# A change to a kernel

A Trainium2 kernel in raw Bass. Each change is traced through the code before it is run; then its result is given, and at the end why.

## The inputs

From the reference program:

~~~python
D_MODEL = 1024
BATCH = 1
SEQ = 512
DEPTH = 2
N_BRANCHES = 4
BRANCH_WIDTH = D_MODEL // 2
D_FF = 2816
ROPE_THETA = 10000.0
NORM_EPS = 1e-6
M2_HEAD_DIM = 64
M2_HEADS = BRANCH_WIDTH // M2_HEAD_DIM
M2_GROUPS = 2
M2_STATE = 64
M2_CONV = 4
M2_CHUNK = 128
M2_CONV_DIM = BRANCH_WIDTH + 2 * M2_GROUPS * M2_STATE
M2_IN = BRANCH_WIDTH + M2_CONV_DIM + M2_HEADS
S5_GROUP = 16
S5_GROUPS = BRANCH_WIDTH // S5_GROUP
S5_STATE = 64
S5_IN = BRANCH_WIDTH
DSA_HEAD_DIM = 64
DSA_HEADS = BRANCH_WIDTH // DSA_HEAD_DIM
DSA_IDX_HEADS = 4
DSA_IDX_DIM = 64
DSA_TOPK = 256
DSA_QBLOCK = 128
DSA_IN = 3 * BRANCH_WIDTH + DSA_IDX_HEADS * DSA_IDX_DIM + DSA_IDX_DIM + DSA_IDX_HEADS
HG_HEADS = 4
HG_KDIM = 128
HG_VDIM = BRANCH_WIDTH // HG_HEADS
HG_CHUNK = 32
HG_IN = 2 * HG_HEADS * HG_KDIM + 2 * BRANCH_WIDTH
D_IN = M2_IN + S5_IN + DSA_IN + HG_IN
IN_SPLITS = [M2_IN, M2_IN + S5_IN, M2_IN + S5_IN + DSA_IN]
kernel_name = "hybrid_gated_ssd_s5_dsa_hgrn2_macaron"
~~~

The reference program's inputs, by name, type and shape:

~~~text
x: float32 [1, 512, 1024]
positions: int32 [1, 512]
ffn1_norm: float32 [2, 1024]
ffn1_w1: float32 [2, 1024, 2816]
ffn1_w3: float32 [2, 1024, 2816]
ffn1_w2: float32 [2, 2816, 1024]
mix_norm: float32 [2, 1024]
w_in: float32 [2, 1024, 5708]
w_gate: float32 [2, 1024, 4096]
w_branch: float32 [2, 4, 512, 1024]
w_out: float32 [2, 1024, 1024]
m2_conv_w: float32 [2, 4, 768]
m2_conv_b: float32 [2, 768]
m2_dt_bias: float32 [2, 8]
m2_a_log: float32 [2, 8]
m2_d: float32 [2, 8]
m2_norm: float32 [2, 512]
s5_lam_re: float32 [2, 32, 64]
s5_lam_im: float32 [2, 32, 64]
s5_b_re: float32 [2, 32, 64, 16]
s5_b_im: float32 [2, 32, 64, 16]
s5_c_re: float32 [2, 32, 16, 64]
s5_c_im: float32 [2, 32, 16, 64]
s5_d: float32 [2, 512]
s5_log_dt: float32 [2, 32]
s5_w_glu: float32 [2, 512, 1024]
dsa_q_norm: float32 [2, 64]
dsa_k_norm: float32 [2, 64]
hg_gamma: float32 [2, 512]
hg_norm: float32 [2, 512]
ffn2_norm: float32 [2, 1024]
ffn2_w1: float32 [2, 1024, 2816]
ffn2_w3: float32 [2, 1024, 2816]
ffn2_w2: float32 [2, 2816, 1024]
~~~

## The kernel

This version passes the check below. Parts that the changes do not touch are left out, as marked.

~~~python
import math
import numpy as np
import concourse.bass as bass
from concourse import mybir
from contextlib import ExitStack
DEPTH, SEQ, DM, DFF = 2, 512, 1024, 2816
BW = DM // 2
P = 128
KT = DM // P
NB = SEQ // P
BT = BW // P
EPS = 1e-6
# ... lines 13 to 27 left out
FFN_LOTS = 2 * FF_TILES + KT * len(THIRDS)
ORDER = (1, 2, 0, 3)
TURN = {g: i for i, g in enumerate(ORDER)}
# ... lines 31 to 36 left out
def script():
# ... lines 38 to 88 left out
    for h in range(4):
        ahead = [[("hg_gates", h + 1, phase)] if h < 3 else [] for phase in range(3)]
# ... lines 91 to 105 left out
        elif step[0] in ("glu", "out"):
            lots.append(step)
        elif step[0] in ("gate", "branch"):
# ... lines 109 to 111 left out
MIX_LOTS = len(MIX)
NLOT = 2 * FFN_LOTS + MIX_LOTS
# ... lines 114 to 125 left out
LOT_AT = {MIX[_i]: MIX0 + _i for _i in range(MIX_LOTS)}
def out_at(kind, i, half=0):
    return OUT0[LOT_AT[(kind, i)]] + half
PAR_SIZES = dict(ffn1_norm=8, mix_norm=8, ffn2_norm=8, conv_w=24, conv_b=6, dt_bias=8, a_log=8, m2_d=4,
                 m2_norm=4, lam_re=16, lam_im=16, log_dt=16, s5_d=4, q_norm=1, k_norm=1, q_norm_s=1, k_norm_s=1, hg_norm=4)
PAR_AT, NPAR = {}, 0
# ... lines 132 to 136 left out
CON_AT, NCON = {}, 0
for _name, _n in CON_SIZES.items():
    CON_AT[_name] = NCON
# ... lines 140 to 144 left out
X_AT, H_AT, RING_AT = 0, 8, 24
MERGED_AT, YHL_AT, ARENA_AT = 48, 56, 64
CON_OFF = 97 * TILE + 96
def trunk(nc, x_in, positions, w_lots, par_in, s5_in, con_in, gamma_in, out, s5_taps, s5_ud):
    f32, f32r, i32, u32 = mybir.dt.float32, mybir.dt.float32r, mybir.dt.int32, mybir.dt.uint32
    ALU, ACT, AX = mybir.AluOpType, mybir.ActivationFunctionType, mybir.AxisListType
    MUL, ADD, SUB = ALU.mult, ALU.add, ALU.subtract
    AFT = ACT
    ctx = ExitStack()
    with ctx:
        def at(name, shape, dt, tile, byte=0):
            return nc.alloc_sbuf_tensor_at(name, shape, dt, offset=BASE + tile * TILE + byte)
        BASE = -(-nc.sbuf_base // 32) * 32
        x = at("x", [P, KT, SEQ], f32, X_AT)
        h_hi = at("h_hi", [P, KT, SEQ], f32r, H_AT)
        h_lo = at("h_lo", [P, KT, SEQ], f32r, H_AT + 8)
# ... lines 161 to 166 stand in the diff
        con = at("con", [P, NCON], f32, 0, CON_OFF)
        par_off = CON_OFF + -(-4 * NCON // 32) * 32
        par = at("par", [P, NPAR], f32, 0, par_off)
# ... lines 170 to 183 left out
        def PC(name, i):
            return PR(name, i, i + 1)
        ident, ones = C("ident"), C("upper", P, 2 * P)
# ... lines 187 to 190 left out
        A, M, Y = ARENA_AT, MERGED_AT, YHL_AT
# ... lines 192 to 194 left out
        gated = at("gated", [P, 2, SEQ], f32, A + 2)
# ... lines 196 to 262 left out
        hv = at("hv", [P, NB, BW], f32, A + 12)
        hg = at("hg", [P, 4, SEQ], f32, A + 16)
# ... lines 265 to 276 stand in the diff
            sq_used sq_sums rstd_ready h_hi_done h_done silu_done gated_done g_hi_done g_done""".split()
        MIXED = """normed_ready h_step mg_hi_done mg_done s5_in s5_step s5_args s5_powers s5_phase s5_rot
# ... lines 279 to 281 left out
            da_ln da_rms da_shifted da_rope da_rot_done da_rel da_relu da_score da_logit da_max da_exp da_rec da_prob
            da_pt_psum da_pt_ready da_pv da_o_done m2_dtb m2_abs m2_dt_ready m2_acs m2_acs_sum m2_acs_hi m2_acs_lo m2_sel m2_acs_turn
# ... lines 284 to 291 stand in the diff
        first, last = S[MIXED[0]].num, S[MIXED[-1]].num
        assert last - first == len(MIXED) - 1
# ... lines 294 to 297 left out
        OUT = Outputs()
        IN_SLOT = [[sum((n + l * NLOT) % 4 == s for l in range(layer) for n in range(NLOT)) for s in range(4)]
                   for layer in range(DEPTH)]
        def out_at(kind, i, half=0):
# ... lines 302 to 313 left out
        def wait_out(eng, t):
            eng.wait_ge(S["out_done"], t + 1)
        def wait_taken(eng, t):
# ... lines 317 to 327 stand in the diff
        def split_lo(eng, n0, it=0):
            if isinstance(it, int) and n0 >= NLOT and OUT.layer == DEPTH - 1:
                return
            s = slot(n0)
            eng.wait_ge(S["hi_done"], 4 * it + (n0 + 1 + OUT.layer * NLOT))
            eng.tensor_tensor(w_lo[:, s], raw[:, s], w_hi[:, s].bitcast(f32), SUB).then_inc(S["lo_done"], 1)
        GAIN = ("ffn1_norm", "mix_norm", "ffn2_norm", "ffn1_norm")
        H_RAW = (0, KT, 3 * KT, 4 * KT)
        def y_bank(f, e):
            return bank[4 + 2 * f + e][:, :].rearrange("p (j t o) -> p j t o", t=S5_Q, o=16)
# ... lines 338 to 347 stand in the diff
            def __init__(self, eng, sem):
                self.eng, self.sem, self.n = eng, sem, 0
# ... lines 350 to 353 left out
            def need(self, n):
                self.eng.wait_ge(self.sem, n)
        @block.tensor
        def _(pe):
            def gemm(n0, it, xh, xl, nk, k0=0, t0=None, ready=None):
                s, t0 = slot(n0), OUT[n0] if t0 is None else t0
                begin(n0, it, t0)
                for k in range(nk):
                    if ready is not None:
                        pe.wait_ge(S[ready[0]], ready[1] + k + 1)
                    m = passes(bank[t0 % 4], s, k0 + k, xh, xl, k, nk)
# ... lines 365 to 371 stand in the diff
                pe.matmul(b[:, :], w_hi[:, s, kw], xl[:, k], start=False, stop=False)
                return pe.matmul(b[:, :], w_lo[:, s, kw], xh[:, k], start=False, stop=(k == nk - 1))
            def gemm_first(n0, xh, xl, ready, base):
                for n in (n0, n0 + 1):
                    begin(n, 0, OUT[n])
                for k in range(KT):
                    pe.wait_ge(S[ready], base + k + 1)
                    for n in (n0, n0 + 1):
                        m = passes(bank[OUT[n] % 4], slot(n), k, xh, xl, k, KT)
                        if k == KT - 1:
                            m.then_inc(S["out_done"], 1)
            def gemm_tokens(n0, cols, lots=1):
                s, w = slot(n0), P * lots
                pe.wait_ge(S["lo_done"], LOT(n0 + lots))
                per = NB // lots
                for b in range(NB):
# ... lines 388 to 391 left out
                    tok = slice(P * b, P * (b + 1))
# ... lines 393 to 397 left out
                    if b % per == per - 1:
                        m.then_inc(S["out_done"], 1)
            def norm_sums(r):
                if OUT.layer == r == 0:
                    pe.wait_ge(S["c_ones"], 16)
                pe.wait_ge(S["sq_used"], KT * (R(r) + 1))
                if r == 1:
                    pe.wait_ge(S["s5_w_done"], len(S5_W_TURNS[0]))
                pe.matmul(bank[6][:, :], ones, sq_sum[:, :], start=True, stop=True).then_inc(S["sq_sums"], 1)
            def ffn(which, nb):
                n, g0 = nb, G(which)
                for th, J in enumerate(THIRDS):
                    if th == 0:
                        start = OUT.layer == which == 0
                        if start:
                            first_lots()
# ... lines 414 to 427 stand in the diff
                    n, g0 = n + 2 * J, g0 + J
# ... lines 429 to 440 stand in the diff
                        for j in range(2):
                            begin(n + j, 0, OUT[n + j])
                        for k in range(J):
                            pe.wait_ge(S["g_done"], g0 - J + k + 1)
                            for j in range(2):
                                m = passes(bank[OUT[n + j] % 4], slot(n + j), k, g_hi, g_lo, k, J)
                                if k == J - 1:
                                    m.then_inc(S["out_done"], 1)
                        for j in (2, 3):
                            gemm(n + j, 0, g_hi, g_lo, J)
                    with pe.Fori(1 if early else 0, 2) as it:
                        for j in range(4):
                            gemm(n + j, it, g_hi, g_lo, J, ready=("g_done", g0 - J) if j == 0 else None)
# ... lines 454 to 497 stand in the diff
                o, tok, s = bank[t % 4][:, 0:2 * P], slice(2 * P * half, 2 * P * (half + 1)), slot(n)
                for k in range(J):
                    pe.matmul(o, w_hi[:, s, k], g_hi[:, k, tok], start=(k == 0), stop=False)
# ... lines 501 to 513 stand in the diff
                    q, jt = st % 4, st // 4
                    for c in range(2):
# ... lines 516 to 520 left out
            def quad(kind, i):
                n0 = LOT_AT[(kind, i)]
                def part(j, k):
                    return passes(bank[(OUT[n0] + j) % 4], slot(n0 + j), k, h_hi, h_lo, k, KT)
# ... lines 525 to 534 left out
                for j in range(4):
# ... lines 536 to 538 left out
                    part(j, KT - 1).then_inc(S["out_done"], 1)
# ... lines 540 to 733 left out
            def m2_prep(phase):
# ... lines 735 to 747 left out
                for j in ((0,), (1,), (2, 3))[phase - 3]:
                    at_ = P * 2 if j == 3 else 0
# ... lines 750 to 853 left out
                         m2_square=m2_square)
# ... lines 855 to 861 stand in the diff
                    pe.wait_ge(S["mix_clear"], 1)
                ffn(0, 0)
                pe.wait_ge(S["c_rest"], 16)
                mixing()
# ... lines 866 to 896 stand in the diff
                    with sp.Fori(first, to) as it:
                        for n in range(4):
                            sp.wait_ge(S["lo_done"], it * 4 + LOT(n - 3))
                            sp.dma_start(raw[:, slot(n)].rearrange("p k m -> p (k m)"),
                                         w_lots[layer * NLOT + it * 4 + n]).then_inc(S["raw_in%d" % slot(n)], 16)
                def lot_after(n):
                    sp.wait_ge(S["lo_done"], LOT(n - 3))
                    load_lot(layer, n)
                def halves_across(g):
                    wait_taken(sp, out_at("qk"[g], 3))
# ... lines 907 to 910 left out
                if layer:
                    sp.wait_ge(S["lo_done"], LOT(4))
                    sp.wait_ge(S["mix_clear"], 1)
                ring(1, 3)
                if layer == 0:
                    sp.dma_start(con[:, upper:freq], con_in[:, upper:freq]).then_inc(S["c_rest"], 16)
# ... lines 917 to 921 left out
                sp.wait_ge(S["s5_tap_d"], 4)
                taps = s5_taps.rearrange("i (j g) c -> g i j c", g=8)
                for g in range(8):
                    sp.dma_start(taps[g], s5_tap[16 * g:16 * g + 16]).then_inc(S["s5_tap_out"], 16)
                ring(MIX0 // 4, MIX0 // 4 + 2)
                sp.wait_ge(S["s5_tap_out"], 16 * 8)
                sp.wait_ge(S["out_done"], OUT[MIX0])
# ... lines 929 to 932 left out
                for i in range(4):
                    wait_taken(sp, out_at("u", i))
                    sp.dma_start(s5_ud[P * i:P * (i + 1)], s5_uc[:, i]).then_inc(S["s5_u_out"], 16)
                next_lot = MIX0 // 4 * 4 + 8
                sp.wait_ge(S["s5_u_out"], 16 * 4)
                u_by_step = s5_ud.rearrange("(g i) t c -> t i g c", i=16)
                for t in range(S5_Q):
                    if t % 4 == 0:
                        lot_after(next_lot + t // 4)
                    sp.dma_start(s5_u[16 * t:16 * t + 16], u_by_step[t]).then_inc(S["s5_u_in"], 16)
# ... lines 943 to 948 left out
                sp.wait_ge(S["s5_y"], 2)
# ... lines 950 to 952 left out
                sp.wait_ge(S["da_rope"], 4)
# ... lines 954 to 957 left out
                sp.wait_ge(S["h_done"], H(H_RAW[2] + KT))
                if layer < DEPTH - 1:
                    load_par(layer + 1)
                ring(turn, NLOT // 4)
                for n in range(NLOT // 4 * 4, NLOT):
                    lot_after(n)
# ... lines 964 to 978 stand in the diff
                split_lo(pool, LOT_AT[(kind, i)] + 4)
            seq = Order(pool, S["pool_seq"])
# ... lines 981 to 1014 left out
            def mixing():
                pool.wait_ge(S["lo_done"], LOT(MIX0 + 4))
                for step in SCRIPT:
# ... lines 1018 to 1022 left out
                    elif step[0] == "quad":
                        pool.wait_ge(S["lo_done"], LOT(LOT_AT[step[1:]] + 5))
# ... lines 1025 to 1030 left out
            for layer in range(DEPTH):
# ... lines 1032 to 1034 left out
                if layer < DEPTH - 1:
                    pool.wait_ge(S["g_done"], G(1) + 1)
                    pool.sem_clear(range(first, last + 1))
                    pool.sem_inc(S["mix_clear"], 1)
        @block.scalar
        def _(act):
# ... lines 1041 to 1043 left out
            def tile_of(r, i, t):
# ... lines 1045 to 1047 left out
                act.activation(h_hi[:, i], x[:, i], AFT.Copy, scale=PC(GAIN[r], i)).then_inc(S["h_hi_done"], 1)
# ... lines 1049 to 1051 left out
            def square(r, i):
                if KT * R(r) + i >= 2:
                    act.wait_ge(S["sq_used"], KT * R(r) + i - 1)
                act.activation(sq[:, i % 2], x[:, i], AFT.Square).then_inc(S["sq_done"], 1)
            def rstd_of(r):
                act.wait_ge(S["sq_sums"], R(r + 1))
                chain(act.activation(rstd[:, :], bank[6][:, :], AFT.Ln, scale=1.0 / DM, bias=epsc[:, :]))
                act.activation(rstd[:, :], rstd[:, :], AFT.Exp, scale=-0.5).then_inc(S["rstd_ready"], 1)
            def ffn(which, nb):
# ... lines 1061 to 1078 stand in the diff
                    if first:
                        up(0, ahead=True)
                    with act.Fori(1 if first else 0, J // 2) as it:
                        up(it)
                    n, g0 = n + 2 * J, g0 + J
                    if which == 0:
                        s5_prepare(2 * th)
                        if OUT.layer == th == 0:
                            trig()
                    if th == len(THIRDS) - 1:
# ... lines 1089 to 1095 stand in the diff
                            tile_of(2 * which + 1, j, (OUT[n + j], 0))
                    else:
                        with act.Fori(0, 2) as it:
                            for j in range(4):
                                split_hi(act, n + j + 4, it)
# ... lines 1101 to 1115 stand in the diff
                act.activation(rope_cos[:, :], ang[:, 1], AFT.Sin, scale=-1.0, bias=half_pi[:, :]) \
                   .then_inc(S["p_trig"], 1)
                act.wait_ge(S["p_gam1"], 1)
                act.activation(gtmp[:, 1], gtmp[:, 0], AFT.Exp).then_inc(S["p_trig"], 1)
            def s5_prepare(phase):
# ... lines 1121 to 1124 left out
                elif phase == 1:
# ... lines 1126 to 1129 left out
                    act.activation(pw(3), pw(1), AFT.Sin, scale=2 * PI).then_inc(S["s5_powers"], 1)
                    act.activation(pw(2), pw(2), AFT.Sin, scale=-2 * PI, bias=half_pi[:, :]).then_inc(S["s5_powers"], 1)
                elif phase == 2:
                    act.wait_ge(S["s5_phase"], 1)
                    chain(act.activation(s5_cos[:, :, :], s5_sin[:, :, :], AFT.Abs))
                    act.activation(s5_sin[:, :, :], s5_sin[:, :, :], AFT.Sin, scale=2 * PI).then_inc(S["s5_rot"], 1)
# ... lines 1136 to 1203 left out
            def gate(g, i):
                n = LOT_AT[("gate%d" % g, i)]
                t, done = OUT[n], KT * TURN[g] + i
# ... lines 1207 to 1301 left out
            def scale(u):
# ... lines 1303 to 1415 left out
            def hg_head(h, phase):
# ... lines 1417 to 1420 left out
                elif phase == 2:
                    act.wait_ge(S["hg_op"], h + 1)
                    for j in range(NB):
                        act.activation(he[:, h % 2, 3, P * j:P * (j + 1)], bank[7][:, P * j:P * (j + 1)], AFT.Square,
                                       scale=P ** -0.5, accum_out=hst[:, h % 2, 0, j:j + 1]).then_inc(S["hg_sq"], 1)
                    act.wait_ge(S["hg_sq"], NB * (h + 1))
                    chain(act.activation(hst[:, h % 2, 1], hst[:, h % 2, 0], AFT.Ln, bias=epsc[:, :]))
                    act.activation(hst[:, h % 2, 1], hst[:, h % 2, 1], AFT.Exp, scale=-0.5).then_inc(S["hg_rms"], 1)
# ... lines 1429 to 1448 left out
            for layer in range(DEPTH):
                OUT.layer = layer
# ... lines 1451 to 1471 stand in the diff
                ffn(1, FFN2_0)
        @block.vector
        def _(dve):
# ... lines 1475 to 1479 left out
            def add_square(r, i):
                V.wait_ge(S["sq_done"], KT * R(r) + i + 1)
                if i == 0:
                    if R(r):
                        V.wait_ge(S["sq_sums"], R(r))
                    V.tensor_copy(sq_sum[:, :], sq[:, 0]).then_inc(S["sq_used"], 1)
                else:
                    V.wait_ge(S["sq_used"], KT * R(r) + i)
                    V.tensor_tensor(sq_sum[:, :], sq_sum[:, :], sq[:, i % 2], ADD).then_inc(S["sq_used"], 1)
            def low(r, i):
                V.wait_ge(S["h_hi_done"], H(H_RAW[r] + i + 1))
                V.scalar_tensor_tensor(h_lo[:, i], x[:, i], PC(GAIN[r], i), h_hi[:, i].bitcast(f32), MUL, SUB) \
                 .then_inc(S["h_done"], 1)
# ... lines 1493 to 1495 left out
            def normalise_h():
                V.wait_ge(S["rstd_ready"], R(2))
                def rest(i):
                    V.wait_ge(S["h_hi_done"], H(2 * KT + i + 1))
# ... lines 1500 to 1520 left out
                rest(KT - 1)
            def ffn(which, nb):
# ... lines 1523 to 1535 stand in the diff
                            V.wait_ge(S["silu_done"], it * 2 + (g0 + q + 1))
                            V.tensor_tensor(gated[:, q], gated[:, q], silu_a[:, q], MUL).then_inc(S["gated_done"], 1)
                            split_lo(V, nbb + 4, it)
# ... lines 1539 to 1544 stand in the diff
                        if OUT.layer == th == 0:
                            angles()
                    def down(j, it):
                        t = OUT[n + j]
                        V.wait_ge(S["out_done"], it * 4 + (t + 1))
# ... lines 1550 to 1552 left out
                    if th == len(THIRDS) - 1:
# ... lines 1554 to 1559 left out
                        if final:
                            for half in range(2):
                                t, tok = OUT[n + KT - 1] + half, slice(2 * P * half, 2 * P * (half + 1))
# ... lines 1563 to 1571 stand in the diff
                                split_lo(V, n + j + 4, it)
                                down(j, it)
                        if which == 0:
# ... lines 1575 to 1591 left out
            def out_start(phase):
                for i in (range(KT - 2), range(KT - 2, KT))[phase]:
                    V.wait_ge(S["merge_used"], KT * (len(ORDER) - 1) + i + 1)
                    V.wait_ge(S["mg_hi_done"], i + 1)
                    TT(mg_lo[:, i], merged[:, i], mg_hi[:, i].bitcast(f32), SUB).then_inc(S["mg_done"], 1)
# ... lines 1597 to 1617 left out
            def s5_prepare(phase):
# ... lines 1619 to 1633 left out
                elif phase == 1:
                    wide = [P, S5_TILES, S5_CH]
                    turns = C("tvec").unsqueeze(1).broadcast_to(wide)
# ... lines 1637 to 1839 left out
            def m2_prep(phase):
# ... lines 1841 to 1845 left out
                for j in ((0,), (1,), (2, 3))[phase - 3] if phase > 2 else ():
                    for g in range(2):
                        V.wait_ge(S["m2_cbp"], 8 if j > 1 else 2 * j + g + 1)
                        w, at_ = SEQ - P * j, P * 2 if j == 3 else 0
# ... lines 1850 to 1974 left out
            def mixing(layer):
# ... lines 1976 to 1991 stand in the diff
                pdo(V.tensor_scalar(ang[:, 1], ang[:, 1], -ROUND, None, ADD))
                c1 = 6.28125
                c2 = float(np.float32(2 * PI - c1))
# ... lines 1995 to 1997 left out
                V.tensor_scalar(ang[:, 0], ang[:, 0], float(np.float32(3.1415925)), -float(np.float32(3.1415925)), ALU.min, ALU.max) \
# ... lines 1999 to 2005 stand in the diff
                for l in range(DEPTH):
                    ins = V.tensor_tensor(gtmp[:, 0, l], gam[:, l], gtmp[:, 2, 0], SUB)
                    if l < DEPTH - 1:
                        pdo(ins)
                ins.then_inc(S["p_gam1"], 1)
                V.wait_ge(S["p_trig"], 3)
# ... lines 2012 to 2019 left out
            for layer in range(DEPTH):
                OUT.layer = layer
# ... lines 2022 to 2036 stand in the diff
                V.wait_ge(S["lo_done"], LOT(FFN2_0 + 4))
                ffn(1, FFN2_0)
def kernel(**inputs):
# ... lines 2040 to 2052 left out
        for J in THIRDS:
# ... lines 2054 to 2076 left out
    parts["glu"] = _np.concatenate([w[:, 0:4], w[:, 4:8]], 3)
    parts["out"] = lots(a["w_out"])
# ... lines 2079 to 2084 stand in the diff
        return _np.repeat(v[:, None, :], P, 1)
    par = dict(ffn1_norm=cols(a["ffn1_norm"]), mix_norm=cols(a["mix_norm"]), ffn2_norm=cols(a["ffn2_norm"]),
               conv_w=_np.concatenate([cols(a["m2_conv_w"][:, k]) for k in range(4)], 2), conv_b=cols(a["m2_conv_b"]),
# ... lines 2088 to 2094 left out
    par = _np.concatenate([par[k] for k in PAR_SIZES], 2)
# ... lines 2096 to 2104 left out
    con = _np.zeros((P, NCON), _np.float32)
# ... lines 2106 to 2117 left out
    put("powers", _np.concatenate([r[:S5_Q + 1], r[S5_Q - 1::-1], 0 * r[:24 - S5_POW]])[None, :])
    put("cmask", _np.where(r[None, :] <= r[:, None], 0.0, NEG))
# ... lines 2120 to 2135 stand in the diff
~~~

## The check

Each version is built for the chip and then run in the instruction-level simulator with its race detector on. The run must end, and the outputs must be finite and agree with the reference within bounds. A version can fail by a data race, a semaphore race, a deadlock, NaN or inf, wrong values, a read of memory that it has not written, or a refusal by the build. The simulator fills memory that was never written with NaN and refuses most reads of bytes that still belong to an earlier tile.

## Change 1, to the kernel above

~~~diff
--- before.py
+++ after.py
@@ -161,6 +161,9 @@
         raw = at("raw", [P, 4, 8, P], f32, RING_AT)
         w_hi = at("w_hi", [P, 4, 8, P], f32r, RING_AT + 8)
         w_lo = at("w_lo", [P, 4, 8, P], f32r, RING_AT + 16)
+        raw_k = at("raw_k", [P, KT, 4, P], f32, RING_AT)
+        w_hi_k = at("w_hi_k", [P, KT, 4, P], f32r, RING_AT + 8)
+        w_lo_k = at("w_lo_k", [P, KT, 4, P], f32r, RING_AT + 16)
         merged = at("merged", [P, KT, SEQ], f32, MERGED_AT)
         y_hi = at("y_hi", [P, BT, SEQ], f32r, YHL_AT)
         y_lo = at("y_lo", [P, BT, SEQ], f32r, YHL_AT + 4)
@@ -265,12 +268,10 @@
         he = at("he", [P, 2, 4, SEQ], f32, A + 20)
         hatt = at("hatt", [P, NB, P], f32, A + 28)
         hS = at("hS", [P, NCH, P], f32, A + 29)
-        x_nat = at("x_nat", [P, NB, DM], f32, ARENA_AT)
         pos_i = at("pos_i", [P, SEQ], i32, ARENA_AT + 16)
         ang = at("ang", [P, 4, SEQ], f32, ARENA_AT + 17)
         gam = at("gam", [P, DEPTH, 4], f32, ARENA_AT + 21)
         gtmp = at("gtmp", [P, 6, DEPTH, 4], f32, ARENA_AT + 22)
-        o_nat = at("o_nat", [P, NB, DM], f32, ARENA_AT)
         banks = nc.alloc_psum_tensor("bank", [P, 8, SEQ], f32)
         bank = [banks[:, i] for i in range(8)]
         STREAM = """raw_in0 raw_in1 raw_in2 raw_in3 hi_done lo_done out_done free0 free1 free2 free3 par_in sq_done
@@ -284,8 +285,8 @@
             m2_acs_done m2_ct m2_xdt_done m2_conv m2_silu m2_cbp m2_cb_done m2_acb m2_seg m2_decay m2_m m2_yp m2_y m2_sq
             m2_ms m2_sum m2_rms m2_yn hg_e hg_fg hg_lf hg_cum hg_ec hg_ke hg_ket hg_ken hg_attp hg_att hg_upd hg_updu hg_turn
             hg_op hg_o hg_ex hg_sq hg_rms hg_yn hg_lc hg_el""".split()
-        ONCE = """act_seq dve_seq pool_seq mix_clear c_con c_ones c_rest c_freq c_x0 c_x1 c_x2 c_x3 c_pos c_gam p_x p_xt
-            p_ang p_trig p_gam1 p_seq e_x e_o e_od e_out""".split()
+        ONCE = """act_seq dve_seq pool_seq mix_clear c_ones c_rest c_pos c_x0 c_x1 c_x2 c_x3 c_x4 c_x5 c_x6 c_x7 c_w0
+            p_hi p_lo p_step p_ang p_trig p_gam1 p_seq e_out""".split()
         S = {}
         for name in MIXED + STREAM + ONCE:
             S[name] = ctx.enter_context(nc.semaphore(name))
@@ -317,11 +318,11 @@
             t0, it = t if isinstance(t, tuple) else (t, 0)
             if isinstance(t, tuple) or t >= 0:
                 eng.wait_ge(S["free%d" % (t0 % 4)], it + (t0 // 4 + 1))
-        def split_hi(act, n0, it=0):
+        def split_hi(act, n0, it=0, taken=False):
             if isinstance(it, int) and n0 >= NLOT and OUT.layer == DEPTH - 1:
                 return
             s = slot(n0)
-            if n0 >= 4:
+            if n0 >= 4 and not taken:
                 act.wait_ge(S["out_done"], USED_AT[n0 - 4] + 4 * it + OUT.layer * OUT0[NLOT])
             act.wait_ge(S["raw_in%d" % s], 16 * (it + (n0 // 4 + 1 + IN_SLOT[OUT.layer][s])))
             act.activation(w_hi[:, s], raw[:, s], AFT.Copy).then_inc(S["hi_done"], 1)
@@ -338,10 +339,13 @@
         def y_columns(f, e):
             y = s5_y2[:, :, P * f:P * (f + 1)].rearrange("p t (j e o) -> p e j t o", e=2, o=16)
             return y[:, e]
+        def first_hi(eng, k):
+            if k % 2:
+                eng.wait_ge(S["hi_done"], k // 2 + 1)
+            else:
+                eng.wait_ge(S["p_hi"], k // 2 + 1)
         def turn_bank(u, e):
             return bank[5 if e and u >= PAIRS - 2 else 6]
-        def last_bank(t, half):
-            return bank[(t - 2 + half) % 4]
         def logit_bank(u, e):
             return bank[(6 if u == 1 else 4) + e]
         class Order:
@@ -365,7 +369,7 @@
                 m.then_inc(S["out_done"], 1)
             def begin(n0, it, t0):
                 pe.wait_ge(S["lo_done"], it * 4 + (n0 + 1 + OUT.layer * NLOT))
-                if t0 >= 4:
+                if t0 >= 4 or not isinstance(it, int):
                     pe.wait_ge(S["free%d" % (t0 % 4)], it + t0 // 4)
             def passes(b, s, kw, xh, xl, k, nk):
                 pe.matmul(b[:, :], w_hi[:, s, kw], xh[:, k], start=(k == 0), stop=False)
@@ -414,14 +418,8 @@
                         else:
                             gemm(n, 0, h_hi, h_lo, KT, ready=("h_done", H(H_RAW[2 * which])))
                             norm_sums(2 * which)
-                            gemm(n + 1, 0, h_hi, h_lo, KT)
-                        gemm(n + 2, 0, h_hi, h_lo, KT)
-                        if start:
-                            begin(3, 0, 3)
-                            norm_sums(0)
-                            first_parts(3, 0, KT).then_inc(S["out_done"], 1)
-                        else:
-                            gemm(n + 3, 0, h_hi, h_lo, KT)
+                            for j in (1, 2, 3):
+                                gemm(n + j, 0, h_hi, h_lo, KT)
                     with pe.Fori(1 if th == 0 else 0, J // 2) as it:
                         for j in range(4):
                             gemm(n + j, it, h_hi, h_lo, KT)
@@ -429,12 +427,8 @@
                     if OUT.layer == DEPTH - 1 and which == 1 and th == len(THIRDS) - 1:
                         for j in range(KT - 1):
                             gemm(n + j, 0, g_hi, g_lo, J, ready=("g_done", g0 - J) if j == 0 else None)
-                            if j:
-                                out_turn(j - 1, OUT[n + j - 1])
-                        last_half(n + KT - 1, J, 0)
-                        out_turn(KT - 2, OUT[n + KT - 2])
-                        last_half(n + KT - 1, J, 1)
-                        last_turn(OUT[n + KT - 1])
+                        for half in range(2):
+                            last_half(n + KT - 1, J, half)
                         return
                     early = which == 0 and th == 1
                     if early:
@@ -454,44 +448,36 @@
                     n += KT
                     if which == 0 and th == 1:
                         s5_taps_of()
-            def x_turn(c):
-                pe.wait_ge(S["c_x%d" % c], 16)
-                for i in (2 * c, 2 * c + 1):
-                    for b in range(NB):
-                        m = pe.transpose(bank[i][:, P * b:P * (b + 1)], x_nat[:, b, P * i:P * (i + 1)], ident)
-                    m.then_inc(S["p_x"], 1)
-            def first_parts(n, k0, k1):
-                for k in range(k0, k1):
+            def keep_busy(n):
+                pe.wait_ge(S["p_seq"], 1)
+                for i in range(n):
+                    pe.matmul(bank[7][:, 0:P], gated[:, 0, 0:P], gated[:, 0, 0:P], start=True, stop=True)
+            def first_lots():
+                def part(j, k, which):
+                    w, h = ((w_hi_k, h_hi), (w_hi_k, h_lo), (w_lo_k, h_hi))[which]
+                    return pe.matmul(bank[j][:, :], w[:, k, j], h[:, k], start=(k == which == 0),
+                                     stop=(k == KT - 1 and which == 2))
+                keep_busy(12)
+                for k in range(KT):
+                    pe.wait_ge(S["h_hi_done"], k + 1)
+                    first_hi(pe, k)
+                    for j in range(4):
+                        part(j, k, 0)
+                    if k == KT - 2:
+                        norm_sums(0)
                     pe.wait_ge(S["h_done"], k + 1)
-                    m = passes(bank[n], n, k, h_hi, h_lo, k, KT)
-                return m
-            def keep_busy(n):
-                for i in range(n):
-                    pe.transpose(bank[7][:, 0:P], ident, ident)
-            def first_lots():
-                keep_busy(6)
-                x_turn(0)
-                keep_busy(12)
-                x_turn(1)
-                begin(0, 0, 0)
-                first_parts(0, 0, 2)
-                x_turn(2)
-                first_parts(0, 2, 4)
-                x_turn(3)
-                begin(1, 0, 1)
-                first_parts(1, 0, 4)
-                for k in range(4, KT):
-                    for n in range(2):
-                        m = first_parts(n, k, k + 1)
+                    for j in range(4):
+                        part(j, k, 1)
+                    if k % 2:
+                        pe.wait_ge(S["lo_done"], k // 2 + 1)
+                    else:
+                        pe.wait_ge(S["p_lo"], k // 2 + 1)
+                    for j in range(4):
+                        m = part(j, k, 2)
                         if k == KT - 1:
                             m.then_inc(S["out_done"], 1)
-            def out_turn(i, t):
-                wait_taken(pe, t)
-                if i in (4, 6):
-                    pe.wait_ge(S["e_o"], NB * (i // 2 - 1))
-                for b in range(NB):
-                    m = pe.transpose(bank[4 + b][:, P * (i % 4):P * (i % 4 + 1)], x[:, i, P * b:P * (b + 1)], ident)
-                m.then_inc(S["e_x"], 1)
+                    if k % 2 and k < KT - 1:
+                        m.then_inc(S["p_step"], 1)
             def last_half(n, J, half):
                 t = OUT[n] + half
                 begin(n, 0, t)
@@ -501,13 +487,6 @@
                     pe.matmul(o, w_hi[:, s, k], g_lo[:, k, tok], start=False, stop=False)
                     m = pe.matmul(o, w_lo[:, s, k], g_hi[:, k, tok], start=False, stop=(k == J - 1))
                 m.then_inc(S["out_done"], 1)
-            def last_turn(t):
-                for half in range(2):
-                    wait_taken(pe, t + half)
-                    for b in range(2):
-                        at_ = P * (2 * half + b)
-                        m = pe.transpose(last_bank(t, half)[:, P * b:P * (b + 1)], x[:, KT - 1, at_:at_ + P], ident)
-                    m.then_inc(S["e_x"], 1)
             def s5_taps_of():
                 pe.wait_ge(S["s5_ca_ready"], 1)
                 for st in range(S5_TILES):
@@ -855,7 +834,6 @@
             def mixing():
                 for step in SCRIPT:
                     STEPS[step[0]](*step[1:])
-            pe.wait_ge(S["c_con"], 16)
             for layer in range(DEPTH):
                 OUT.layer = layer
                 if layer:
@@ -866,31 +844,29 @@
                 ffn(1, FFN2_0)
         @block.sync
         def _(sp):
-            turns, upper, freq = P, CON_AT["blk"], CON_AT["invfreq"]
+            upper, freq = CON_AT["blk"], CON_AT["invfreq"]
             def load_lot(layer, n):
                 s = (layer * NLOT + n) % 4
                 sp.dma_start(raw[:, s].rearrange("p k m -> p (k m)"), w_lots[layer * NLOT + n]) \
                   .then_inc(S["raw_in%d" % s], 16)
             def load_par(layer):
                 sp.dma_start(par[:, :], par_in[layer]).then_inc(S["par_in"], 16)
-            def load_x(c):
-                cols = slice(2 * P * c, 2 * P * (c + 1))
-                sp.dma_start(x_nat[:, :, cols], x_in.rearrange("(b p) m -> p b m", p=P)[:, :, cols]) \
-                  .then_inc(S["c_x%d" % c], 16)
-            sp.dma_start(con[:, 0:turns], con_in[:, 0:turns]).then_inc(S["c_con"], 16)
+            def load_x(k):
+                sp.dma_start(x[:, k], x_in[k]).then_inc(S["c_x%d" % k], 16)
+            def load_first(k):
+                done = S["raw_in%d" % (k // 2)] if k % 2 else S["c_x%d" % k if k else "c_w0"]
+                sp.dma_start(raw_k[:, k].rearrange("p j m -> p (j m)"), w_lots[k // 2][:, 4 * P * (k % 2):4 * P * (k % 2 + 1)]) \
+                  .then_inc(done, 16)
             load_x(0)
             load_par(0)
-            load_lot(0, 0)
-            load_x(1)
-            load_x(2)
-            load_lot(0, 1)
-            load_x(3)
-            load_lot(0, 2)
-            load_lot(0, 3)
-            sp.dma_start(con[:, turns:upper], con_in[:, turns:upper]).then_inc(S["c_ones"], 16)
+            load_first(0)
+            for k in range(1, KT):
+                load_x(k)
+                load_first(k)
+            sp.dma_start(con[:, 0:upper], con_in[:, 0:upper]).then_inc(S["c_ones"], 16)
             sp.dma_start(pos_i[:, :], positions.partition_broadcast(P)).then_inc(S["c_pos"], 16)
-            sp.dma_start(con[:, freq:NCON], con_in[:, freq:NCON]).then_inc(S["c_freq"], 16)
-            sp.dma_start(gam[:, :, :], gamma_in).then_inc(S["c_gam"], 16)
+            sp.dma_start(con[:, freq:NCON], con_in[:, freq:NCON]).then_inc(S["c_pos"], 16)
+            sp.dma_start(gam[:, :, :], gamma_in).then_inc(S["c_pos"], 16)
             for layer in range(DEPTH):
                 OUT.layer = layer
                 def ring(first, to):
@@ -964,15 +940,15 @@
                 for n in range(NLOT, NLOT + 4 if layer < DEPTH - 1 else NLOT):
                     sp.wait_ge(S["lo_done"], LOT(n - 3))
                     load_lot(layer + 1, n - NLOT)
-            outs = out.rearrange("(b p) m -> p b m", p=P)
-            for done, a, b in ((NB, 0, BW), (2 * NB, BW, DM - 2 * P), (3 * NB, DM - 2 * P, DM - P)):
-                sp.wait_ge(S["e_o"], done)
-                sp.dma_start(outs[:, :, a:b], o_nat[:, :, a:b]).then_inc(S["e_out"], 16)
-            sp.wait_ge(S["e_o"], 3 * NB + 1)
-            sp.dma_start(outs[:, 0:2, DM - P:DM], o_nat[:, 0:2, DM - P:DM]).then_inc(S["e_out"], 16)
-            sp.wait_ge(S["e_od"], 1)
-            sp.dma_start(outs[:, 2:4, DM - P:DM], o_nat[:, 2:4, DM - P:DM]).then_inc(S["e_out"], 16)
-            sp.wait_ge(S["e_out"], 80)
+            n = NLOT - KT
+            for i in range(KT - 1):
+                wait_taken(sp, OUT[n + i])
+                sp.dma_start(out[i], x[:, i]).then_inc(S["e_out"], 16)
+            for half in range(2):
+                tok = slice(2 * P * half, 2 * P * (half + 1))
+                wait_taken(sp, OUT[n + KT - 1] + half)
+                sp.dma_start(out[KT - 1][:, tok], x[:, KT - 1, tok]).then_inc(S["e_out"], 16)
+            sp.wait_ge(S["e_out"], 16 * (KT + 1))
         @block.gpsimd
         def _(pool):
             def after(kind, i):
@@ -1061,18 +1037,21 @@
                 n, g0 = nb, G(which)
                 start = OUT.layer == which == 0
                 if start:
-                    split_hi(act, 4)
+                    for i in range(3):
+                        act.wait_ge(S["p_step"], i + 1)
+                        split_hi(act, 4 + i, taken=True)
                 rstd_of(2 * which)
                 for th, J in enumerate(THIRDS):
                     def up(it, ahead=False):
                         for q in range(2):
                             na, nbb = n + 2 * q, n + 2 * q + 1
                             ta = OUT[na]
-                            if q or not ahead:
+                            if not ahead:
                                 split_hi(act, na + 4, it)
                             act.wait_ge(S["free%d" % (ta % 4)], it + (ta // 4 + 1))
                             act.activation(silu_a[:, q], silu_a[:, q], AFT.Silu).then_inc(S["silu_done"], 1)
-                            split_hi(act, nbb + 4, it)
+                            if q or not ahead:
+                                split_hi(act, nbb + 4, it)
                             act.wait_ge(S["gated_done"], it * 2 + (g0 + q + 1))
                             act.activation(g_hi[:, it * 2 + q], gated[:, q], AFT.Copy).then_inc(S["g_hi_done"], 1)
                     first = start and th == 0
@@ -1089,7 +1068,6 @@
                         if which == 1 and OUT.layer == DEPTH - 1:
                             for j in range(4):
                                 split_hi(act, n + j + 4)
-                            out_parts(OUT[n + KT - 1])
                             return
                         for j in range(KT):
                             split_hi(act, n + j + 4)
@@ -1101,15 +1079,6 @@
                         if which == 0:
                             s5_prepare(2 * th + 1)
                     n += KT
-            def out_parts(t):
-                for done, a, b in ((4, 0, BW), (6, BW, DM - 2 * P), (7, DM - 2 * P, DM - P)):
-                    act.wait_ge(S["e_x"], done)
-                    for k in range(NB):
-                        act.activation(o_nat[:, k, a:b], bank[4 + k][:, a % BW:a % BW + b - a], AFT.Copy) \
-                           .then_inc(S["e_o"], 1)
-                act.wait_ge(S["e_x"], KT)
-                act.activation(o_nat[:, 0:2, DM - P:DM], last_bank(t, 0)[:, 0:2 * P].rearrange("p (k m) -> p k m", k=2),
-                               AFT.Copy).then_inc(S["e_o"], 1)
             def trig():
                 act.wait_ge(S["p_ang"], 2)
                 act.activation(rope_sin[:, :], ang[:, 0], AFT.Sin, scale=C("sign", 0, 1)).then_inc(S["p_trig"], 1)
@@ -1451,21 +1420,20 @@
                 if layer:
                     act.wait_ge(S["mix_clear"], 1)
                 else:
-                    act.wait_ge(S["p_seq"], 1)
+                    act.wait_ge(S["p_seq"], 2)
                     act.activation(warm, epsc, AFT.Copy)
                     act.wait_ge(S["par_in"], 16)
-                    for i in range(KT):
-                        act.wait_ge(S["p_x"], i + 1)
-                        act.activation(h_hi[:, i], bank[i][:, :], AFT.Copy, scale=PC(GAIN[0], i)) \
-                           .then_inc(S["h_hi_done"], 1)
-                        act.activation(x[:, i], bank[i][:, :], AFT.Copy).then_inc(S["p_xt"], 1)
-                        if i in (1, 3):
-                            split_hi(act, i // 2)
-                    split_hi(act, 2)
-                    split_hi(act, 3)
-                    act.wait_ge(S["p_xt"], KT)
-                    for i in range(KT):
-                        square(0, i)
+                    for k in range(KT):
+                        act.wait_ge(S["c_x%d" % k], 16 if k == 0 or k % 2 else 32)
+                        act.activation(h_hi[:, k], x[:, k], AFT.Copy, scale=PC(GAIN[0], k)).then_inc(S["h_hi_done"], 1)
+                        if k == 0:
+                            act.wait_ge(S["c_w0"], 16)
+                        elif k % 2:
+                            act.wait_ge(S["raw_in%d" % (k // 2)], 16)
+                        act.activation(w_hi_k[:, k], raw_k[:, k], AFT.Copy).then_inc(S["hi_done" if k % 2 else "p_hi"], 1)
+                        if k:
+                            square(0, k - 1)
+                    square(0, KT - 1)
                 ffn(0, 0)
                 act.wait_ge(S["c_rest"], 16)
                 mixing()
@@ -1523,13 +1491,14 @@
                 n, g0 = nb, G(which)
                 V.wait_ge(S["rstd_ready"], R(2 * which + 1))
                 for th, J in enumerate(THIRDS):
-                    with V.Fori(0, J // 2) as it:
+                    def up(it, ahead=False):
                         for q in range(2):
                             na, nbb = n + 2 * q, n + 2 * q + 1
                             ta, tb = OUT[na], OUT[nbb]
                             V.wait_ge(S["out_done"], it * 4 + (ta + 1))
                             V.tensor_tensor(silu_a[:, q], bank[ta % 4][:, :], rstd[:, :], MUL).then_inc(S["free%d" % (ta % 4)], 1)
-                            split_lo(V, na + 4, it)
+                            if q or not ahead:
+                                split_lo(V, na + 4, it)
                             V.wait_ge(S["out_done"], it * 4 + (tb + 1))
                             V.tensor_tensor(gated[:, q], bank[tb % 4][:, :], rstd[:, :], MUL).then_inc(S["free%d" % (tb % 4)], 1)
                             V.wait_ge(S["free%d" % (tb % 4)], it + (tb // 4 + 1))
@@ -1539,6 +1508,11 @@
                             V.wait_ge(S["g_hi_done"], it * 2 + (g0 + q + 1))
                             V.tensor_tensor(g_lo[:, it * 2 + q], gated[:, q], g_hi[:, it * 2 + q].bitcast(f32), SUB) \
                              .then_inc(S["g_done"], 1)
+                    first = OUT.layer == which == th == 0
+                    if first:
+                        up(0, ahead=True)
+                    with V.Fori(1 if first else 0, J // 2) as it:
+                        up(it)
                     n, g0 = n + 2 * J, g0 + J
                     if which == 0:
                         s5_prepare(2 * th)
@@ -1563,9 +1537,6 @@
                                 wait_out(V, t)
                                 V.scalar_tensor_tensor(x[:, KT - 1, tok], bank[t % 4][:, 0:2 * P], 0.5, x[:, KT - 1, tok],
                                                        MUL, ADD).then_inc(S["free%d" % (t % 4)], 1)
-                            V.wait_ge(S["e_x"], KT + 1)
-                            V.tensor_copy(o_nat[:, 2:4, DM - P:DM], last_bank(OUT[n + KT - 1], 1)[:, 0:2 * P]
-                                          .rearrange("p (k m) -> p k m", k=2)).then_inc(S["e_od"], 1)
                     else:
                         with V.Fori(0, 2) as it:
                             for j in range(4):
@@ -1976,16 +1947,16 @@
                 layer_at[0] = layer
                 for step in SCRIPT:
                     STEPS[step[0]](*step[1:])
+            V.memset(gated[:, 0, 0:P], 0.0).then_inc(S["p_seq"], 1)
             V.memset(epsc[:, :], EPS).then_inc(S["p_seq"], 1)
             V.memset(half_pi[:, :], PI / 2).then_inc(S["p_seq"], 1)
             V.memset(roundc[:, :], ROUND).then_inc(S["p_seq"], 1)
             def angles():
                 p = Order(V, S["p_seq"])
-                p.n = 3
+                p.n = 4
                 def pdo(ins):
                     p.need(p.do(ins))
-                V.wait_ge(S["c_pos"], 16)
-                V.wait_ge(S["c_freq"], 16)
+                V.wait_ge(S["c_pos"], 48)
                 pdo(V.tensor_copy(ang[:, 2], pos_i[:, :]))
                 pdo(V.tensor_scalar(ang[:, 0], ang[:, 2], C("invfreq", 0, 1), None, MUL))
                 pdo(V.tensor_scalar(ang[:, 1], ang[:, 0], 1.0 / (2 * PI), ROUND, MUL, ADD))
@@ -1999,7 +1970,6 @@
                  .then_inc(S["p_ang"], 1)
                 V.wait_ge(S["p_ang"], 1)
                 V.scalar_tensor_tensor(ang[:, 1], ang[:, 0], -1.0, ang[:, 0], MUL, ALU.max).then_inc(S["p_ang"], 1)
-                V.wait_ge(S["c_gam"], 16)
                 pdo(V.tensor_copy(gtmp[:, 2, 0], gam[:, 0]))
                 for l in range(1, DEPTH):
                     pdo(V.tensor_tensor(gtmp[:, 2, 0], gtmp[:, 2, 0], gam[:, l], ALU.max))
@@ -2022,15 +1992,19 @@
                 if layer:
                     V.wait_ge(S["mix_clear"], 1)
                 else:
-                    for i in range(KT):
-                        V.wait_ge(S["p_xt"], i + 1)
-                        low(0, i)
-                        if i in (1, 3):
-                            split_lo(V, i // 2)
-                    split_lo(V, 2)
-                    split_lo(V, 3)
-                    for i in range(KT):
-                        add_square(0, i)
+                    def first_low(k):
+                        low(0, k)
+                        first_hi(V, k)
+                        V.tensor_tensor(w_lo_k[:, k], raw_k[:, k], w_hi_k[:, k].bitcast(f32), SUB) \
+                         .then_inc(S["lo_done" if k % 2 else "p_lo"], 1)
+                    first_low(0)
+                    for k in range(1, KT - 1):
+                        first_low(k)
+                        add_square(0, k - 1)
+                    add_square(0, KT - 2)
+                    add_square(0, KT - 1)
+                    first_low(KT - 1)
+                    split_lo(V, 4)
                 ffn(0, 0)
                 V.wait_ge(S["c_rest"], 16)
                 mixing(layer)
@@ -2079,6 +2053,7 @@
     stream = ffn_lots(a["ffn1_w1"], a["ffn1_w3"], a["ffn1_w2"]) + [parts[kind][:, i] for kind, i in MIX] \
         + ffn_lots(a["ffn2_w1"], a["ffn2_w3"], a["ffn2_w2"])
     w_lots = _np.stack(stream, 1).reshape(DEPTH * NLOT, P, 8 * P)
+    w_lots[0:4] = w_lots[0:4].reshape(4, P, 4, 2, P).transpose(2, 1, 3, 0, 4).reshape(4, P, 8 * P)
     def cols(v):
         return v.reshape(DEPTH, -1, P).transpose(0, 2, 1)
     def rows(v):
@@ -2120,16 +2095,16 @@
     put("sign", _np.where(r[:, None] % 64 < 32, -1.0, 1.0))
     put("invfreq", (_np.float32(10000.0) ** (-(r % 32).astype(_np.float32) / _np.float32(32)))[:, None])
     gamma = a["hg_gamma"].reshape(DEPTH, 4, P).transpose(2, 0, 1)
-    arrays = dict(x=a["x"].reshape(SEQ, DM), positions=a["positions"].reshape(SEQ), w_lots=w_lots, par=par,
+    arrays = dict(x=a["x"].reshape(SEQ, KT, P).transpose(1, 2, 0), positions=a["positions"].reshape(SEQ), w_lots=w_lots, par=par,
                   s5=s5_in, con=con, gamma=gamma)
     nc = _bacc.Bacc("TRN2", target_bir_lowering=False, num_devices=1, dynamic_dma_scratch_size=1024)
     args, feed = [], {}
     for name, v in arrays.items():
         feed["in_" + name] = _np.ascontiguousarray(v)
         args.append(nc.dram_tensor("in_" + name, v.shape, _mybir.dt.from_np(v.dtype), kind="ExternalInput").ap())
-    args.append(nc.dram_tensor("out_x", (SEQ, DM), _mybir.dt.float32, kind="ExternalOutput").ap())
+    args.append(nc.dram_tensor("out_x", (KT, P, SEQ), _mybir.dt.float32, kind="ExternalOutput").ap())
     args.append(nc.dram_tensor("s5_taps", (16, 32, 2 * P), _mybir.dt.float32, kind="Internal").ap())
     args.append(nc.dram_tensor("s5_ud", (BW, S5_Q, S5_CH), _mybir.dt.float32, kind="Internal").ap())
     trunk(nc, *args)
     r = _run(nc, [feed], core_ids=[0])
-    return r.results[0]["out_x"].reshape(1, SEQ, DM)
+    return r.results[0]["out_x"].reshape(DM, SEQ).T.reshape(1, SEQ, DM)
~~~

### Trace

1. Hunks in order.
- `raw_k`, `w_hi_k`, `w_lo_k` are k-major views of the ring bytes. `x_nat` and `o_nat` go.
- ONCE loses `c_con`, `c_freq`, `c_gam`, `p_x`, `p_xt`, `e_x`, `e_o`, `e_od` and gains `c_x4..7`, `c_w0`, `p_hi`, `p_lo`, `p_step`.
- `split_hi` gets `taken`; `first_hi` arrives; `last_bank` goes.
- `begin` also waits on `free` for a loop register.
- PE: `first_lots` covers lots 0-3 over banks 0-3; `keep_busy` uses bank 7; the output transposes go.
- SP: k-wise loads of x and weights; output stored directly from `x`.
- ACT and DVE: new opening order, a peeled first `up`, no output copies.
- `p_seq` counts shift by one; `c_pos` collects three DMAs.
- Host: first four lots permuted, x and output transposed.

2. Layout. A ring slot has 8*P elements and one k of `raw_k` has 4*P, so slot s holds k=2s and 2s+1. The host reshapes lots 0-3 to (j,p,s,half,m) and transposes to (s,p,half,j,m). `load_first(5)` takes `w_lots[2][:, 512:1024]`: s=2, half=1, K tile 5, columns (j,m). That matches `raw_k[:, 5]`. Layer 1 starts at row NLOT and is untouched. x becomes (KT,P,SEQ), and the returned `reshape(DM, SEQ).T` inverts it.

3. Load semaphores. `c_x2` receives 16 from x and 16 from the weights, and ACT waits for 32, the full sum. Odd k waits for `c_x` 16, then `raw_in(k//2)` 16. k=0 uses `c_x0` 16 and `c_w0` 16. `c_pos` is awaited only at 48. Can a partial mixture meet a wait? The Trainium skill (DMA page) warns of two DMAs sharing one semaphore when an intermediate value is awaited; here only totals are.

4. Weight splitting. `hi_done` rises at k=1,3,5,7 to 4 and `p_hi` at k=0,2,4,6 to 4; `lo_done` and `p_lo` do likewise. `first_hi(pe,0)` waits `p_hi`>=1, k=1 waits `hi_done`>=1, k=6 waits `p_hi`>=4, k=7 waits `hi_done`>=4. All match.

5. Ring reuse. SP's `ring(1,3)` waits, for lot 4, `lo_done` >= 4+LOT(-3)=1, which k=1's low part raises. Is k=0's read of raw finished? ACT's read is behind `p_hi`, awaited by DVE; DVE's own k=0 operation is earlier in its queue, which the Trainium skill calls strict FIFO, and held operations finish in turn. The old `begin` for lots 4-7 relied on the same kind of order, through `lo_done` following the bank read. `raw_in0` then reaches 32, and `split_hi(4)` waits 16*(0+1+1)=32.

6. Overwriting w_hi and w_lo. `p_step` rises after the third pass of k=1, 3 and 5. `split_hi(4, taken=True)` waits 1 and overwrites slot 0, k=0,1. PE had waited `p_lo`>=1 and `lo_done`>=1 before those passes, so DVE's reads of `w_hi_k[:,0:2]` are past too. Lots 5 and 6 wait 2 and 3. Lot 7 holds k=6,7 and keeps the `out_done` wait. DVE's `split_lo(4)` waits `hi_done`>=5, which follows `p_step` 1. Every slot is protected.

7. Counting the peeled trip. ACT: lots 4,5,6 before `rstd_of`; in `up(0)` q=0 splits none, q=1 splits only 7. DVE: lot 4 before `ffn`; q=0 skips 4 and splits 5; q=1 splits 6 and 7. Totals on both are 8, and trip it=1 begins with lot 8. `V.Fori(1, J//2)` matches PE's range.

8. Bank reuse. With `split_lo(4)` ahead of the read of bank 0, does `lo_done`=5 still guard bank 0 for lot 4? No, but `begin` now waits `free0` >= it + 0 = 1, raised by the read of bank 0 into `silu_a`. Trip it=2 waits 2. The new wait restores what the moved split used to imply; lots with t0>=4 already had it.

9. Deadlock in the opening. ACT trip k does h_hi k, w_hi k, square k-1; `square(0,i)` waits `sq_used`>=i-1. Square 7 waits 6, raised by `add_square(0,5)` after `first_low(6)`. DVE adds 6, then 7, then runs `first_low(7)`. PE at k=6 waits `sq_used`>=8, which depends on ACT and DVE only, plus `c_ones`. ACT then waits for `p_step` 3, raised at k=5, and for `sq_sums`, raised at k=6. DVE's last `split_lo(4)` needs lot 4, loaded after `lo_done` 1. No cycle.

10. PSUM. `start=(k == which == 0)` is true once per bank j, and stop comes at k=7, which=2. The four groups sit in four banks; `norm_sums` is in bank 6, so no group's bits are cleared by another. All four final matmuls raise `out_done`, to 4.

11. `keep_busy` reads `gated[:, 0, 0:P]`. Who writes it? DVE's first memset, `p_seq`=1, awaited by PE. Plain f32 operands match those in `norm_sums`. DVE next writes `gated` after `out_done`>=2, behind these matmuls. ACT's `epsc` wait moved to 2, and `p.n = 4` matches four memsets. Whether `sq` aliases `gated` is decided by left-out lines.

12. Constants. `con[:, 0:upper]` holds `ident` and `ones`; the removed `c_con` wait is replaced on PE by `c_ones` in the first `norm_sums`, ahead of later transposes. `invfreq` onward is behind `c_pos` 48, and `gam` too. Semaphore names in ONCE number 24 before and 24 after.

13. Output. SP uses n = NLOT-KT and `wait_taken(OUT[n+i])`, the condition the removed `out_turn` used before reading `x[:, i]`. The last tile is stored by halves after OUT+0 and OUT+1, each raised by its `x` update. Seven plus two DMAs give 144 = 16*(KT+1). DVE's `e_x` wait goes with its raiser, the waits on ACT's `e_o` likewise. PE's last halves still call `begin`, which waits on `free`.

14. Weighing. No printed line leads to a failure. The riskiest new access is lot 4's result in bank 0 after the early `split_lo(V, 4)`; the widened `free` wait in `begin` closes it. Next is the early overwrite of w_hi slots, closed by `p_step`. What remains is hidden aliasing of `gated` and left-out uses of removed names. The forecast is a pass.

Verdict before the run: it passes the check (chance of passing: 84 in 100).

### Result

The version passed the check. It also gave the right result on a Trainium2 chip.

## Why change 1 passed

A near version failed with a data race:

~~~text
PsumBankConflict: PSUM bank conflict (core 0): DVE READ(bank) and the earlier PE WRITE(bank) both use PSUM bank 0, partitions 0-31, and nothing orders them: the earlier instruction is PE instruction #125 and engine DVE is only synchronized with PE instructions through #106.
Prior Instruction I-336 :  PE Matmult out=[dt.float32@bank_set:[[4096, 128], [1, 512]]] in=[dt.float32r@h_hi_50_set+2560:[[4096, 128], [1, 512]], dt.float32r@w_hi_53_set+640:[[4096, 128], [1, 128]]] start_tensor_calc=False stop_tensor_calc=False tile_size=(128, 128) tile_position=(0, 0) 
[cut]
~~~

From that version to this one:

~~~diff
--- before.py
+++ after.py
@@ -370,5 +370,5 @@
             def begin(n0, it, t0):
                 pe.wait_ge(S["lo_done"], it * 4 + (n0 + 1 + OUT.layer * NLOT))
-                if t0 >= 4:
+                if t0 >= 4 or not isinstance(it, int):
                     pe.wait_ge(S["free%d" % (t0 % 4)], it + t0 // 4)
             def passes(b, s, kw, xh, xl, k, nk):
~~~

The weakest place is bank 0 between lots 0 and 4. The vector opening now ends with `split_lo(V, 4)`, before `ffn` reads bank 0 into `silu_a`. The peeled `up(0, ahead=True)` skips that split after the read. In the tensor loop from `it` = 1, lot 4 waits for `lo_done` >= 1*4 + 0 + 1 = 5, which the early split raises. That value therefore no longer shows that bank 0 was read. Here t0 is `OUT[n]` = 0, so `if t0 >= 4` skips the `free0` wait. With `or not isinstance(it, int)`, the loop waits for `free0` >= 1 + 0, raised only by that read.

The near version lacks only this condition. Its message names a DVE read and a PE write of bank 0 with nothing ordering them. The prior matmul reads `h_hi` at +2560 = 5*512 and `w_hi` at +640 = 5*128, so k = 5 of slot 0, which fits lot 4 (likely; the lot is not named). Lots 5, 6 and 7 keep their splits behind the reads of banks 1, 2 and 3.

The deciding fact comes from the code and the message. The PSUM page adds that two engines on one bank and quadrant collide. The near version was not run on a chip.

The trace in hindsight. The forecast was right. Step 8 decided it: it asks whether `lo_done` = 5 still guards bank 0, answers no, and closes the case with `free0` >= 1, exactly where the near version fails. Recounted: 24 semaphores in `ONCE` before and after, `lo_done` 8 after the peeled trip, and 9 stores giving 144. Steps 11 and 14 left open an alias of `gated` and unseen uses of removed names; the passing run shows that neither does harm here. Step 5 used `LOT`, whose definition is left out, with the value 1 that fits its other uses.

To carry over. When a change moves a semaphore increment ahead of a PSUM read, check whether a later matmul's wait used that increment as proof of the read. In a loop peeled to start at 1, check that bank-free waits guarded by the base index still apply.
